# A change to a kernel

A Trainium2 kernel in raw Bass. Each change is traced through the code before it is run; then its result is given, and at the end why.

## The inputs

From the reference program:

~~~python
D_MODEL = 1024
BATCH = 1
SEQ = 128
DEPTH = 2
DEC_BATCH = 1
DEC_SEQ = 512
PAST_LEN = 128
GRID_W = 64
HEAD_DIM = 64
A_HEADS = 8
A_KV_HEADS = 2
B_HEADS = 8
NA_ROWS = 8
NA_COLS = 16
Q_BLOCK = 128
ROPE_THETA = 10000.0
D_INNER = 2 * D_MODEL
SSD_HEAD_DIM = 64
SSD_HEADS = D_INNER // SSD_HEAD_DIM
SSD_GROUPS = 4
SSD_STATE = 128
SSD_CONV = 5
SSD_CHUNK = 128
D_FF = 2816
N_MOD = 9
N_ATTN_LAYERS = (DEPTH + 1) // 2
N_SSD_LAYERS = DEPTH // 2
EPS = 1e-6
A_Q = A_HEADS * HEAD_DIM
A_KV = A_KV_HEADS * HEAD_DIM
B_W = B_HEADS * HEAD_DIM
ATTN_IN = A_Q + 2 * A_KV + 3 * B_W
ATTN_OUT = A_Q + B_W
SSD_BC = SSD_GROUPS * SSD_STATE
SSD_CONV_DIM = D_INNER + 2 * SSD_BC
SSD_IN = D_INNER + SSD_CONV_DIM + 2 * SSD_HEADS
kernel_name = "hybrid_flow_gqa_natten_ssd_macaron"
~~~

The reference program's inputs, by name, type and shape:

~~~text
x_prompt: float32 [1, 128, 1024]
x_sample: float32 [1, 512, 1024]
cache_attn_k: float32 [1, 1, 128, 2, 64]
cache_attn_v: float32 [1, 1, 128, 2, 64]
cache_na_k: float32 [1, 1, 128, 8, 64]
cache_na_v: float32 [1, 1, 128, 8, 64]
state_ssd_fwd: float32 [1, 1, 32, 64, 128]
state_ssd_bwd: float32 [1, 1, 32, 64, 128]
c: float32 [1, 1024]
c_ctx: float32 [1024]
w_mod: float32 [2, 1024, 9216]
b_mod: float32 [2, 9216]
norm_pre: float32 [2, 3, 1024]
norm_post: float32 [2, 3, 1024]
ffn_w_gate: float32 [2, 2, 1024, 2816]
ffn_w_up: float32 [2, 2, 1024, 2816]
ffn_w_down: float32 [2, 2, 2816, 1024]
attn_w_in: float32 [1, 1024, 2304]
attn_w_out: float32 [1, 1024, 1024]
attn_q_norm: float32 [1, 64]
attn_k_norm: float32 [1, 64]
na_rpb: float32 [1, 8, 15, 31]
ssd_w_in: float32 [1, 1024, 5184]
ssd_conv_w: float32 [1, 5, 3072]
ssd_conv_b: float32 [1, 3072]
ssd_dt_bias: float32 [1, 64]
ssd_a_log: float32 [1, 2, 32]
ssd_d: float32 [1, 32]
ssd_norm: float32 [1, 2048]
ssd_w_out: float32 [1, 2048, 1024]
~~~

## The kernel

This version passes the check below. Parts that the changes do not touch are left out, as marked.

~~~python
import concourse.bass as bass
from concourse import mybir
from contextlib import ExitStack
import numpy as np
F32 = mybir.dt.float32
F32R = mybir.dt.float32r
ACT = mybir.ActivationFunctionType
ALU = mybir.AluOpType
AXX = mybir.AxisListType.X
D = 1024
KD = D // 128
CTX, LAT = 128, 512
T = CTX + LAT
# ... lines 14 to 22 left out
HD = 64
BLK = T // 128
ZT, XT, BCT = 16, 16, 8
# ... lines 26 to 39 left out
def phases_of(s):
# ... lines 41 to 48 left out
    return [Phase("sz", s, AHEAD, KD, "F", "sz", freer="act"), Phase("sdt", s, 1, KD, "M", "sdt"),
            Phase("szB", s, ZT - AHEAD, KD, "M", "sz", AHEAD, freer="act"), Phase("sx", s, XT + BCT, KD, "M", "sx"),
            Phase("soutA", s, KD, KD, "M", "soutA"),
            Phase("soutB", s, KD, KD, "L", "soutB")]
def units_of(phases):
    units = []
    for p in phases:
# ... lines 56 to 63 left out
        else:
            order = [*range(XT, p.N), *range(XT)] if p.name == "sx" else range(p.N)
# ... lines 66 to 75 left out
        u.before = [tenant[b] for b in u.banks if b in tenant]
# ... lines 77 to 99 left out
GROUPS, GH = 4, 8
LATE = (4, 3, 2)
PREPASS = [(j, g) for g in range(GROUPS) for j in LATE]
ITEMS = [(j, g) for j in range(BLK) for g in range(GROUPS)]
STATES = [(j, g, 1) for j, g in PREPASS] + [(j, g, w) for j, g in ITEMS for w in ((0, 1) if j == 0 else (0,) if j < BLK - 1 else ())]
# ... lines 105 to 123 left out
        job.before = []
# ... lines 125 to 130 left out
def build(nc, d, subs):
# ... lines 132 to 147 left out
    with ctx:
# ... lines 149 to 190 left out
        vt = at("vt", [128, BLK, 128], 55296)
# ... lines 192 to 206 left out
        xs = at("xs", [128, XT + BCT, T], 0)
# ... lines 208 to 212 left out
        dtt = at("dtt", [128, BLK, 64], 83968)
        da = at("da", [128, BLK, 64], 85248)
        wdt = at("wdt", [128, 2, BLK, 32], 86528)
        cd = at("cd", [128, BLK, 64], 87808)
        dtr = at("dtr", [128, T], 89088)
        cw = at("cw", [128, 24, 6], 91648)
        svec = at("svec", [128, 2 * XT + 64 + 1], 92224)
        dvec, gvec, arow, dtb = svec[:, 0:XT], svec[:, XT:2 * XT], svec[:, 32:96], svec[:, 96:97]
# ... lines 221 to 226 left out
        ec = at("ec", [128, 2, BLK, 32], 89088)
        lndt = at("lndt", [128, BLK, 64], 90368)
        cols_a = mflat[:, 0:1280].rearrange("p (j r) -> p j r", j=BLK)
        cols_d = nbuf[:, T:3 * T].rearrange("p (j r) -> p j r", j=BLK)
# ... lines 231 to 242 left out
        xtok = nbuf[:, 0:1024].rearrange("p (b c) -> p b c", b=2)
        ssq = nbuf[:, 1024:1024 + T]
        rflat = raw[:, :, :].rearrange("p a b -> p (a b)")
        xw = rflat[:, 0:1024].rearrange("p (b c) -> p b c", b=2)
# ... lines 247 to 252 left out
        P = ctx.enter_context(nc.psum_tensor("P", [128, 8, 512], F32))
# ... lines 254 to 337 left out
        wdt_done = sem("wdt_done")
# ... lines 339 to 344 left out
        x_cp = sem("x_cp")
        b_tr = sem("b_tr")
        b_cp = sem("b_cp")
        cb_done = sem("cb_done")
        xw_done = sem("xw_done")
        s_sum = sem("s_sum")
        s_done = sem("s_done")
# ... lines 352 to 354 left out
        m_done = sem("m_done")
# ... lines 356 to 380 left out
        def chunk(j):
            return slice(128 * j, 128 * j + 128)
# ... lines 383 to 393 left out
        def y_bank(i):
            return 7 if ITEMS[i][0] == BLK - 1 and i % 2 else 6
# ... lines 396 to 434 left out
        def _(sp):
# ... lines 436 to 484 left out
            def ssd_states(p):
# ... lines 486 to 491 left out
                for i, (j, g) in enumerate(ITEMS):
                    if i >= 2:
                        sp.wait_ge(y_done, i - 1)
                    sp.dma_start(zin[:, i % 2, :, :], d["zspill"][4 * g:4 * g + 4][:, :, chunk(j)].rearrange("f p t -> p f t")).then_inc(z_back[i % 2], 16)
                    if 1 <= i <= GROUPS:
                        for w in range(2):
                            k = 2 * (i - 1) + w
                            sp.wait_ge(s_done, len(PREPASS) + k + 1)
                            sp.dma_start(d["s_ctx"][w][:, 512 * (i - 1):512 * i], so[:, k % 4, :]).then_inc(st_out[k % 4], 16)
                sp.wait_ge(y_done, len(ITEMS))
# ... lines 502 to 528 left out
        def _(pool):
            G = nc.gpsimd
            def add_square(kind, s, h, k):
                i = added_before(kind, s) + ADDED[kind].index(k)
# ... lines 533 to 537 left out
            def blocks(j, t):
                n = 2 * j + t
                if n == 0:
                    pool.wait_ge(rows_done, 2)
                    pool.wait_ge(unit_done, by_name["soutA", 4].u0)
                    pool.wait_ge(xs_done, XT + BCT + 2)
                if n >= 2:
                    pool.wait_ge(seg_done, 2 * (GROUPS * (j - 1) + 2 * t + 2))
                G.tensor_tensor(rk[t].rearrange("p (h l) -> p h l", h=GH), bc_mid(rk_rows[:, t, chunk(j)], GH), bc_last(hmask, 128),
# ... lines 547 to 551 left out
            def offs(i):
                pool.wait_ge(offm_done, i - GROUPS + 1)
                G.tensor_tensor(toff[:, i % 2, 0:512], toff[:, i % 2, 0:512], toff[:, i % 2, 512:1024], ALU.add).then_inc(off_sum, 1)
            def squares(i):
                j, g = ITEMS[i]
# ... lines 557 to 559 left out
                if g == 0:
                    G.tensor_tensor(ssq[:, chunk(j)], sq4[:, 0:128], sq4[:, 128:256], ALU.add).then_inc(g_add, 1)
                else:
# ... lines 563 to 565 left out
                    G.tensor_tensor(ssq[:, chunk(j)], ssq[:, chunk(j)], sq4[:, 0:128], ALU.add).then_inc(g_add, 1)
            def scan():
                blocks(0, 0)
                blocks(0, 1)
                for i in range(-1, len(ITEMS)):
                    nxt = i + 1
                    if nxt < len(ITEMS):
                        both(nxt, 0)
                        if ITEMS[nxt][0]:
# ... lines 575 to 578 left out
                    if nxt < len(ITEMS):
                        j, g = ITEMS[nxt]
                        if g % 2 and j + 1 < BLK:
                            blocks(j + 1, g // 2)
                squares(len(ITEMS) - 1)
# ... lines 584 to 607 left out
        def _(act):
# ... lines 609 to 614 left out
            def square(kind, s, h, k):
# ... lines 616 to 621 left out
                elif k - 2 in ADDED[kind]:
                    act.wait_ge(ssq_add[h], added_before(kind, s) + ADDED[kind].index(k - 2) + 1)
                elif k - 2 in DIRECT[kind]:
                    act.wait_ge(sq_sum[h], direct_before(kind, s) + DIRECT[kind].index(k - 2) + 1)
                src = x if kind == PRE else ft
                nc.scalar.square(sq_slot(h, k), half(src[:, k, :], h)).then_inc(sq_done[h], 1)
            def post_factor(s, k):
                act.wait_ge(fac_ready, 2 * s + 2)
                act.wait_ge(sq_done[0], KD * norm_no(POST, s) + k + 1)
                for c, t0, t1 in SIDES[0]:
                    ins = nc.scalar.activation(ft[:, k, t0:t1], ft[:, k, t0:t1], ACT.Identity, scale=gp[:, k, c:c + 1])
                ins.then_inc(fac_done, 1)
            def root(kind, s, h):
# ... lines 635 to 638 left out
                else:
                    act.wait_ge(tot_done[h], n)
                    act.wait_ge(consts, 1)
                    nc.scalar.activation(rb[:, h, :], norm_total(kind, s, h), ACT.Ln, bias=eps[:, 0:1], scale=1.0 / D).then_inc(lg_done[h], 1)
                act.wait_ge(lg_done[h], n)
                nc.scalar.activation(rb[:, h, :], rb[:, h, :], ACT.Exp, scale=-0.5).then_inc(rb_ready[h], 1)
# ... lines 645 to 683 left out
            def head_root(k):
# ... lines 685 to 688 left out
                nc.scalar.activation(two(r), P[:, 6:8, 0:C], ACT.Ln, bias=eps[:, 0:1], scale=1.0 / HD).then_inc(hq_log, 1)
                act.wait_ge(hq_log, k + 1)
                nc.scalar.activation(r, r, ACT.Exp, scale=-0.5).then_inc(hq_root, 1)
# ... lines 692 to 700 left out
            def exps(job):
# ... lines 702 to 704 left out
                for h in range(2):
                    act.wait_ge(nm_done, maxima(job, h))
                    nc.scalar.activation(pb[:, i % 2, h, 0:job.n], score(job)[:, h, :], ACT.Exp, bias=st[:, 1, q, h:h + 1],
                                         scale=1.0 if job.kind[0] == "n" else HD ** -0.5,
                                         accum_out=st[:, 2, q, h:h + 1]).then_inc(p_done, 1)
            def shares(job):
                i, q = job.i, job.i % 4
                act.wait_ge(rc_done, i - 15)
                for h in range(2):
                    p = pb[:, i % 2, h, 0:job.n]
                    nc.scalar.activation(p, p, ACT.Copy, scale=st[:, 3, q, h:h + 1]).then_inc(pn_done, 1)
# ... lines 716 to 736 left out
                for i in range(len(jobs) + 1):
                    if i and jobs[i - 1].kind != "gl":
                        shares(jobs[i - 1])
                    if i < len(jobs):
                        exps(jobs[i])
                        if jobs[i].kind == "nl" and jobs[i].b == 3 and jobs[i].t < 2:
                            load_bias(jobs[i].t + 2)
                    if i:
                        turn(jobs[i - 1])
            def convolved(u):
                q, n = u.u - u.p.u0, u.n
                b = q % 2
                if n == 20:
                    for i in range(4):
                        act.wait_ge(z_out[i], 16 * len(z_units[i::4]))
                act.wait_ge(conv_done, q + 3)
                nc.scalar.activation(xs[:, n, 0:CTX], cv[:, b, 0:CTX], ACT.Silu)
                nc.scalar.activation(xs[:, n, CTX:T], cv[:, b, CTX + 4:T + 4], ACT.Silu).then_inc(xs_done, 1)
            def decays(m):
                A = nc.scalar.activation
                if m == 0:
                    act.wait_ge(sp_dve, 1)
                    A(ex[0:64, :], neg[0:64, :], ACT.Exp).then_inc(sp_act, 1)
                    act.wait_ge(sp_dve, 2)
                    A(sp_ln[0:64, :], up[0:64, :], ACT.Ln).then_inc(sp_act, 1)
                    act.wait_ge(ssd_in, 64)
                    A(arow, arow, ACT.Exp).then_inc(sp_act, 1)
                    nc.scalar.copy(identr, ident)
                    nc.scalar.copy(tmaskr, tmask)
                if m == 2:
                    act.wait_ge(dt_floor, 1)
                    A(lndt[:, :, :], lndt[:, :, :], ACT.Ln).then_inc(ln_done, 1)
                if m == 3:
                    act.wait_ge(dec_sum, 1)
                    A(wdt[:, :, :, :], P[:, 6, 0:320].rearrange("p (w j h) -> p w j h", w=2, j=BLK), ACT.Exp).then_inc(dec_exp, 1)
                    A(cd[:, :, :], P[:, 7, 0:320].rearrange("p (j h) -> p j h", j=BLK), ACT.Exp).then_inc(dec_exp, 1)
                if m == 4:
                    act.wait_ge(dec_sum, 2)
                    A(ec[:, :, :, :], P[:, 6, 0:320].rearrange("p (w j h) -> p w j h", w=2, j=BLK), ACT.Exp).then_inc(dec_exp, 1)
                if m in (5, 6):
                    act.wait_ge(rows_sum, m - 4)
                    if m == 6:
                        act.wait_ge(rows_done, 1)
                    nc.scalar.copy(hi_rows.bitcast(F32R), flat(3)[:, 0:T]).then_inc(rows_hi, 1)
            def scan():
                A = nc.scalar.activation
                act.wait_ge(xs_done, XT + BCT + 2)
                for g in range(GROUPS):
                    act.wait_ge(b_tr, g + 1)
                    if g:
                        act.wait_ge(s_sum, len(LATE) * g)
                    nc.scalar.copy(btok[:, 0:128 * len(LATE)], P[:, 5, 0:128 * len(LATE)]).then_inc(b_cp, 1)
                def tokens_of(j):
                    act.wait_ge(b_tr, GROUPS + j + 1)
                    act.wait_ge(s_sum, sum(1 for x in STATES[len(PREPASS):] if x[0] < j) + len(PREPASS))
                    nc.scalar.copy(btok[:, :], P[:, 7, :]).then_inc(b_cp, 1)
                def exps(i, hf):
                    act.wait_ge(seg_done, 2 * i + hf + 1)
                    if i >= 2:
                        act.wait_ge(diag_done, i - 1)
                    A(em[:, i % 2, 512 * hf:512 * hf + 512], P[:, 0, :], ACT.Exp).then_inc(e_done, 1)
# ... lines 798 to 803 stand in the diff
                    if i:
                        act.wait_ge(g_add, i)
                    nc.scalar.square(sq4[:, :].rearrange("p (q l) -> p q l", q=4), xs[:, 4 * g:4 * g + 4, chunk(j)]).then_inc(g_sq, 1)
                for i in range(-1, len(ITEMS)):
                    nxt = i + 1
                    if nxt < len(ITEMS):
                        act.wait_ge(x_tr, len(PREPASS) + nxt + 1)
                        if nxt >= 2:
                            act.wait_ge(diag_done, nxt - 1)
                            act.wait_ge(xw_done, max(n for n, x in enumerate(STATES) if n >= len(PREPASS) and x[0:2] <= ITEMS[nxt - 2]) + 1)
                        nc.scalar.copy(xtok[:, nxt % 2, :], P[:, 2, :]).then_inc(x_cp, 1)
                        exps(nxt, 0)
# ... lines 816 to 824 stand in the diff
                    nc.scalar.copy((xh if f < KD else yh)[:, f % KD, :], xs[:, f, :]).then_inc(y_high, 1)
                for f in range(KD):
                    high_y(f)
                square_y(len(ITEMS) - 1)
                for f in range(KD, ZT):
                    high_y(f)
            for c in range(2):
                for q in range(2):
                    act.wait_ge(cond_spread, 2 * c + q + 1)
                    nc.scalar.activation(sc[c][:, 512 * q:512 * q + 512], P[:, 2 * c + q, :], ACT.Silu).then_inc(silu_c, 1)
                if c == 0:
                    act.wait_ge(cols_in, 16)
                    nc.scalar.activation(cond_cols[:, :, :], cond_cols[:, :, :], ACT.Silu).then_inc(cols_silu, 1)
            for h in range(2):
                act.wait_ge(x_in[h], 16)
                for k in range(KD):
                    square(PRE, 0, h, k)
            root(PRE, 0, 0)
            root(PRE, 0, 1)
            high(units[0])
            for q in range(2):
                act.wait_ge(scale_sum, 1)
                nc.scalar.copy(scale_rows[0:2, 512 * q:512 * q + 512], P[0:2, 4 + q, :]).then_inc(scale_cp, 1)
            high(units[1])
            for k in range(KD):
                shifted(0, 0, k)
                if k == KD - 3:
                    high(units[2])
            for u in units:
                p, s = u.p, u.p.s
                if 2 < u.u + 2 < len(units):
                    high(units[u.u + 2])
                where, i = u.place
                if p.name == "ain" and not where:
                    prepare(i - AHEAD)
                if where == "L0" and i:
                    post_square(s, 0, units[p.u0 + i - 1], i - 1)
                    post_factor(s, i - 1)
                if where == "L1":
                    window0(s, i, (p.name, s))
                if where == "F0" and not s and i in FIRST_NORMED:
                    shifted(0, 1, FIRST_NORMED[i])
                if where == "F0" and s:
                    last = phases_of(s - 1)[-1].name
                    window1(s, i, (last, s - 1))
                if s == 2 and p.name == "guA" and u.u == p.u0 + 2 * AHEAD:
                    act.wait_ge(sc_in, 32)
                    for c in range(2):
                        nc.scalar.activation(sc[c][:, :], sc[c][:, :], ACT.Silu).then_inc(silu_c, 1)
                if p.name in ("guA", "guB") and u.n % 2 == 0:
                    if u.event >= 2:
                        act.wait_ge(hh_done, u.event - 1)
                    act.wait_ge(unit_done, u.u + 1)
                    nc.scalar.activation(tokens(sg[:, u.event % 2, :], u), acc(u), ACT.Silu).then_inc(sg_done, 1)
                elif p.name == "sx":
                    q, n = u.u - p.u0, u.n
                    b = q % 2
                    act.wait_ge(unit_done, u.u + 1)
                    act.wait_ge(conv_done, q + 1)
                    nc.scalar.copy(pad[:, b, 2:2 + CTX], acc(u)[:, 0, 0:CTX])
# ... lines 885 to 890 left out
                elif p.name in ("sz", "szB"):
                    if p.name == "szB":
                        decays(u.n)
                    i, n = z_units.index(u), p.w0 + u.n
# ... lines 895 to 901 left out
                    nc.scalar.activation(z, z, ACT.Copy, scale=gvec[:, n:n + 1]).then_inc(z_scaled, 1)
# ... lines 903 to 914 left out
        def _(dve):
# ... lines 916 to 929 left out
            def update(s, h, pair):
                dve.wait_ge(rb_ready[h], norm_no(POST, s) + 1)
                k = 2 * pair
                scale = rb[:, h, :]
                f2 = ft[:, k:k + 2, C * h:C * h + C]
                if h == 0:
                    dve.wait_ge(fac_done, KD * s + k + 2)
                    me(V.tensor_tensor(f2, f2, bc_mid(scale, 2), ALU.mult))
                else:
                    dve.wait_ge(fac_ready, 2 * s + 2)
                    for j in (k, k + 1):
                        me(V.scalar_tensor_tensor(half(ft[:, j, :], h), half(ft[:, j, :], h), gp[:, j, 1:2], scale,
# ... lines 942 to 984 left out
            def mod_tile(t):
# ... lines 986 to 992 left out
                products = first_products[:, :] if t < KD else nbuf[:, 0:D]
                for c in range(2):
                    if t == 0:
                        dve.wait_ge(silu_c, 2 * c + 2)
                    V.scalar_tensor_tensor(products if c == 0 else w, w, 1.0, sc[c][:, :], ALU.mult, ALU.mult,
# ... lines 998 to 1012 left out
            def prepare(i):
# ... lines 1014 to 1017 left out
                if i == 6:
                    dve.wait_ge(va_tr, 1)
                    V.tensor_copy(vt[:, :, :], flat(3)[:, 0:T].rearrange("p (b c) -> p b c", b=BLK)).then_inc(at_free, 1)
            def front(job):
# ... lines 1022 to 1030 left out
                factor = -1.0 if job.kind[0] == "n" else -HD ** -0.5
# ... lines 1032 to 1073 left out
            def decays(m):
# ... lines 1075 to 1100 left out
                if m == 2:
                    dve.wait_ge(dt_tr, 1)
                    me(V.tensor_copy(dtt[:, :, :], P[:, 7, 0:320].rearrange("p (j h) -> p j h", j=BLK)))
# ... lines 1104 to 1106 left out
                    V.scalar_tensor_tensor(da[:, :, :], dtt[:, :, :], -1.0, bc_mid(arow, BLK), ALU.mult, ALU.mult).then_inc(da_done, 1)
# ... lines 1108 to 1110 left out
                if m == 3:
                    dve.wait_ge(ln_done, 1)
                    for src, dst in ((da, cols_a), (lndt, cols_d)):
                        rows = dst.rearrange("p j (g w k h) -> p j g w k h", g=GROUPS, w=2, k=4)
                        heads = src[:, :, :].rearrange("p j (w g h) -> p j w g h", w=2, g=GROUPS)
                        for w in range(2):
                            for k in range(4):
                                if src is da or k >= 2:
                                    ins = V.tensor_scalar(rows[:, :, :, w, k, :], heads[:, :, w, :, :],
                                                          -1.0 if src is da and k >= 2 else 1.0, None, ALU.mult)
                    ins.then_inc(cols_done, 1)
                    dve.wait_ge(dec_exp, 2)
                    for w in range(2):
                        ins = V.tensor_tensor(wdt[:, w, :, :], wdt[:, w, :, :], dtt[:, :, 32 * w:32 * w + 32], ALU.mult)
                    ins.then_inc(wdt_done, 1)
                if m in (5, 6):
                    t = m - 5
                    rows, hi = rk_rows[:, t, :], hi_rows
                    dve.wait_ge(rows_hi, t + 1)
                    me(V.tensor_scalar(rows, flat(3)[:, 0:T], kmask[:, 0:1], None, ALU.mult))
                    me.wait()
                    me(V.scalar_tensor_tensor(rows, hi, kmask[:, 1:2], rows, ALU.mult, ALU.add))
                    me.wait()
                    me(V.tensor_scalar(lk[:, t, :], rows, kmask[:, 2:3], kmask[:, 3:4], ALU.mult, ALU.add))
                    me.wait()
                    V.tensor_scalar(rows, rows, kmask[:, 3:4], kmask[:, 2:3], ALU.mult, ALU.add).then_inc(rows_done, 1)
            def scan():
                heads = lambda ap: ap.rearrange("p (h q) -> p h q", h=GH)
                def weighted(n, src):
                    j, g, w = STATES[n]
                    if n >= 2:
                        dve.wait_ge(s_sum, n - 1)
                    V.tensor_tensor(heads(xw[:, n % 2, :]), heads(src), bc_last(wdt[:, w, j, GH * g:GH * g + GH], HD),
                                    ALU.mult).then_inc(xw_done, 1)
                def take(n):
                    j, g, w = STATES[n]
                    cols = slice(512 * g, 512 * g + 512)
                    dve.wait_ge(s_sum, n + 1)
                    if j == 0:
                        k = n - len(PREPASS)
                        if k >= 4:
                            dve.wait_ge(st_out[k % 4], 16)
                        V.tensor_copy(so[:, k % 4, :], P[:, 4 if n % 2 else 7, :]).then_inc(s_done, 1)
                        return
                    decay = bc_last(cd[:, j, 32 * w + GH * g:32 * w + GH * g + GH], HD)
                    if w == 0:
                        src = dst = sf[:, cols]
                        bank = 7
                    else:
                        src, dst = sbw[:, j - 1, cols], sbw[:, j - 2, cols]
                        bank = 4 if n % 2 else 7
                    dve.wait_ge(s_done, n) if n else None
                    me(V.tensor_tensor(heads(dst), heads(src), decay, ALU.mult))
                    me.wait()
                    V.tensor_tensor(dst, dst, P[:, bank, :], ALU.add).then_inc(s_done, 1)
                dve.wait_ge(lo_done, by_name["soutA", 4].u0 + 2)
                dve.wait_ge(wdt_done, 1)
                for q in range(len(PREPASS) + 1):
                    if q < len(PREPASS):
                        dve.wait_ge(x_tr, q + 1)
                        weighted(q, P[:, 6 if q % 2 else 2, :])
                    if q:
                        if q == 1:
                            dve.wait_ge(st_in, 32)
                        take(q - 1)
# ... lines 1176 to 1182 stand in the diff
                    j, g = ITEMS[i]
                    dve.wait_ge(diag_done, i + 1)
                    for q in range(4):
                        y = xs[:, 4 * g + q, chunk(j)]
                        ins = V.scalar_tensor_tensor(y, y, dvec[:, 4 * g + q:4 * g + q + 1], P[:, y_bank(i), 128 * q:128 * q + 128], ALU.mult, ALU.add)
                    ins.then_inc(y_evac, 1)
                    dve.wait_ge(y_evac, i + 1)
                    dve.wait_ge(z_back[i % 2], 16 * (i // 2 + 1))
                    y = xs[:, 4 * g:4 * g + 4, chunk(j)]
                    V.tensor_tensor(y, y, zin[:, i % 2, :, :], ALU.mult).then_inc(y_done, 1)
                def takes(i):
                    for n, x in enumerate(STATES):
                        if n >= len(PREPASS) and x[0:2] == ITEMS[i]:
                            if x[0]:
                                dve.wait_ge(off_done, i - GROUPS + 1)
                            take(n)
                def low_y(f):
                    h, l = (xh, xl) if f < KD else (yh, yl)
                    k = f % KD
                    dve.wait_ge(y_high, f + 1)
                    if f >= KD:
                        dve.wait_ge(y_split, f - KD + 1)
                    V.tensor_tensor(l[:, k, :], xs[:, f, :], h[:, k, :].bitcast(F32), ALU.subtract).then_inc(y_split, 1)
                for i in range(-1, len(ITEMS)):
                    nxt = i + 1
                    if 0 <= i < GROUPS:
                        takes(i)
                    if nxt < len(ITEMS):
                        j, g = ITEMS[nxt]
                        if j:
                            if nxt < GROUPS + 2:
                                for k in range(2):
                                    dve.wait_ge(st_out[2 * (nxt % 2) + k], 32)
                            if nxt >= GROUPS + 2:
                                dve.wait_ge(diag_done, nxt - 1)
                            dve.wait_ge(off_done, nxt - GROUPS + 1)
                            V.tensor_tensor(toff[:, nxt % 2, :].rearrange("p (w h q) -> p w h q", w=2, h=GH),
                                            P[:, 4:6, :].rearrange("p w (h q) -> p w h q", h=GH),
                                            ec[:, :, j, GH * g:GH * g + GH].rearrange("p w (h o) -> p w h o", o=1).to_broadcast([128, 2, GH, HD]),
# ... lines 1222 to 1228 stand in the diff
                    if i >= GROUPS:
                        takes(i)
                    if i == len(ITEMS) - 1:
                        for f in range(KD):
                            low_y(f)
                    if i >= 0:
                        take_y(i)
                for f in range(KD, ZT):
                    low_y(f)
            def gated_floor():
                dve.wait_ge(g_tot, 1)
                V.tensor_scalar(ey[:, :, :], P[:, 6:8, 0:C], EPS / (128 * ZT), EPS * EPS,
                                ALU.mult, ALU.add).then_inc(g_eps, 1)
            for t in range(KD - 1):
                mod_tile(t)
            low(units[0])
            mod_tile(KD - 1)
            low(units[1])
            dve.wait_ge(in_sem, 16 * 4)
            for h in range(2):
                dve.wait_ge(x_in[h], 16)
            def with_bias(lo, n):
                dve.wait_ge(mod_mac, made(lo + n))
                me(V.tensor_tensor(mod[:, lo:lo + n, :], mod[:, lo:lo + n, :], bmod[:, lo:lo + n, :], ALU.add))
                me.wait()
            def pre_factor(s):
                m0 = SHIFT[s]
                if s:
                    with_bias(m0, 2 * KD)
                else:
                    with_bias(0, KD)
                    dve.wait_ge(scale_tr, 1)
                    me(V.tensor_tensor(mod[:, KD:2 * KD, :], P[:, 3, 0:2 * KD].rearrange("p (t c) -> p t c", c=2), bmod[:, KD:2 * KD, :], ALU.add))
                    me.wait()
                V.scalar_tensor_tensor(ga[:, :, :], mod[:, m0 + KD:m0 + 2 * KD, :], 1.0, npre[:, s, :, :],
                                       ALU.add, ALU.mult).then_inc(fac_ready, 1)
            def post_factor(s):
                m0 = SHIFT[s] + 2 * KD
                with_bias(m0, KD)
                V.scalar_tensor_tensor(gp[:, :, :], mod[:, m0:m0 + KD, :], 1.0 if s % 3 == 1 else 0.5, npost[:, s, :, :],
                                       ALU.mult, ALU.mult).then_inc(fac_ready, 1)
            pre_factor(0)
            for k in range(KD):
                normed(0, 0, k)
                if k:
                    lows(0, 0, k - 1)
                if k == KD - 2:
                    low(units[2])
            lows(0, 0, KD - 1)
            for u in units:
                p, s, n = u.p, u.p.s, u.n
                where, i = u.place
                if where == "L0" and i == 0:
                    post_factor(s)
                    if s < last_sub:
                        pre_factor(s + 1)
                if where == "L1":
                    window0(s, i)
                if where == "F0" and s:
                    window1(s, i)
# ... lines 1289 to 1320 left out
                elif p.name == "ain":
                    if n < 6:
                        ins = V.tensor_copy(tokens(pt[:, n, :], u), acc(u))
                    else:
                        factor = HD ** -0.5 if n < 10 else 1.0
# ... lines 1326 to 1371 left out
        def _(pe):
# ... lines 1373 to 1401 left out
            def first_units(us):
                for u in us:
                    pe.wait_ge(lo_done, u.u + 1)
                for k in range(KD):
                    pe.wait_ge(xn_ready[0], k + 1)
                    for u in us:
                        ins = products(u, k, xh, xl)
                        if k == KD - 1:
                            ins.then_inc(unit_done, 1)
            def products(u, k, rh, rl):
                for w, m in ((wh, rh), (wh, rl), (wl, rh)):
                    for i, h in enumerate(u.hs):
                        ins = nc.tensor.matmul(P[:, u.banks[i], 0:C], w[:, u.u % SPLITS, k * 128:(k + 1) * 128],
                                               m[:, k, C * h:C * h + C],
                                               start=(k == 0 and w is wh and m is rh),
                                               stop=(k == u.p.nk - 1 and w is wl))
                return ins
            def unit(u):
# ... lines 1420 to 1424 left out
                for k in range(p.nk):
# ... lines 1426 to 1450 left out
                    ins = products(u, k, rh, rl)
# ... lines 1452 to 1533 left out
            def prepare(i, tenth, s):
# ... lines 1535 to 1546 left out
                if tenth == 0 and i == 6:
                    pe.wait_ge(at_free, 5)
                    for b in range(BLK):
                        ins = nc.tensor.transpose(flat(3)[:, 128 * b:128 * b + 128], pt[:, 5, 128 * b:128 * b + 128], ident)
                    ins.then_inc(va_tr, 1)
            mm = nc.tensor.matmul
            def decays(place, s):
                if place == (2, 0):
                    pe.wait_ge(sp_dve, 3)
                    pe.wait_ge(xn_ready[1], KD * (s + 1))
                    for j in range(BLK):
                        ins = nc.tensor.transpose(P[:, 7, 64 * j:64 * j + 64], dtr[0:64, chunk(j)], ident[0:64, 0:64])
                    ins.then_inc(dt_tr, 1)
                if place == (3, 0):
                    pe.wait_ge(da_done, 1)
                    for w in range(2):
                        mm(P[:, 6, 160 * w:160 * w + 160].rearrange("p (j h) -> p j h", j=BLK), tri[:, 2 + w, :],
                           da[:, :, 32 * w:32 * w + 32], start=True, stop=True)
                    mm(P[:, 7, 0:320], ones[:, :], da[:, :, :].rearrange("p j h -> p (j h)"), start=True, stop=True).then_inc(dec_sum, 1)
                if place == (4, 0):
                    pe.wait_ge(dec_exp, 2)
                    for w in range(2):
                        ins = mm(P[:, 6, 160 * w:160 * w + 160].rearrange("p (j h) -> p j h", j=BLK), tri[:, w, :],
                                 da[:, :, 32 * w:32 * w + 32], start=True, stop=True)
                    ins.then_inc(dec_sum, 1)
                if place in ((5, 0), (6, 5)):
                    t = place[0] - 5
                    pe.wait_ge(cols_done, 1)
                    if t == 0:
                        pe.wait_ge(dec_exp, 3)
                    else:
                        pe.wait_ge(rows_done, 1)
                    for j in range(BLK):
                        for r in range(4):
                            c = 128 * t + 32 * r
                            rows = flat(3)[32 * r:32 * r + 32, chunk(j)]
                            mm(rows, cols_d[:, j, c:c + 32], ident, start=True, stop=False)
                            ins = mm(rows, cols_a[:, j, c:c + 32], tri[:, r % 2, :], start=False, stop=True)
                    ins.then_inc(rows_sum, 1)
            def scan(last):
                pe.wait_ge(freed["dve"], last.freed)
                pe.wait_ge(rows_done, 2)
                def turn_x(j, g, bank):
                    for q in range(4):
                        ins = nc.tensor.transpose(P[:, bank, 128 * q:128 * q + 128], xs[:, 4 * g + q, chunk(j)], ident)
                    ins.then_inc(x_tr, 1)
                def turn_b(j, bank):
                    for g in range(GROUPS):
                        ins = nc.tensor.transpose(P[:, bank, 128 * g:128 * g + 128], xs[:, XT + g, chunk(j)], ident)
                    ins.then_inc(b_tr, 1)
                def state(n, bank):
                    j, g, w = STATES[n]
                    pe.wait_ge(xw_done, n + 1)
                    c = LATE.index(j) if n < len(PREPASS) else g
                    mm(P[:, bank, :], btok[:, 128 * c:128 * c + 128], xw[:, n % 2, :], start=True, stop=True).then_inc(s_sum, 1)
                def turn_late(g):
                    for c, j in enumerate(LATE):
                        ins = nc.tensor.transpose(P[:, 5, 128 * c:128 * c + 128], xs[:, XT + g, chunk(j)], ident)
                    ins.then_inc(b_tr, 1)
                for q in range(len(PREPASS) + 1):
                    if q < len(PREPASS):
                        j, g = PREPASS[q]
                        pe.wait_ge(xs_done, BCT + 4 * g + 4 + 2)
                        if q >= 2:
                            pe.wait_ge(xw_done, q - 1)
                        turn_x(j, g, 6 if q % 2 else 2)
                        if q == 0:
                            turn_late(0)
                    if q:
                        pe.wait_ge(b_cp, (q - 1) // len(LATE) + 1)
                        if q >= 3:
                            pe.wait_ge(s_done, q - 2)
# ... lines 1619 to 1630 stand in the diff
                    pe.wait_ge(rk_done, 2 * j + t + 1)
                    if i or hf:
                        pe.wait_ge(e_done, 2 * (2 * i + hf))
                    for w in range(2):
                        r = 64 * (g % 2) + 32 * w
                        mm(P[:, w, :], lk[r:r + 32, t, chunk(j)], rk[t][r:r + 32, 512 * hf:512 * hf + 512], start=True, stop=False)
                    for w in range(2):
                        ins = mm(P[:, w, :].rearrange("p (h l) -> p h l", h=4), identr, bc_mid(tmaskr[:, w, :], 4),
                                 start=False, stop=True)
                    ins.then_inc(seg_done, 1)
                def states_of(i):
                    j, g = ITEMS[i]
                    for n, x in enumerate(STATES):
                        if n >= len(PREPASS) and x[0:2] == (j, g):
                            pe.wait_ge(b_cp, GROUPS + j + 1)
                            pe.wait_ge(s_done, n - 1 if j == 0 else n)
                            state(n, 4 if j == 0 and n % 2 else 7)
                for i in range(-1, len(ITEMS)):
                    nxt = i + 1
                    if 0 <= i < GROUPS:
                        states_of(i)
                    if nxt < len(ITEMS):
                        j, g = ITEMS[nxt]
                        if nxt == 0:
                            pe.wait_ge(xw_done, len(PREPASS))
# ... lines 1656 to 1663 stand in the diff
                                pe.wait_ge(s_done, len(PREPASS) + 2 * GROUPS)
                            else:
                                pe.wait_ge(offm_done, nxt - GROUPS)
                            pe.wait_ge(st_in, 32)
                            if j >= 2:
                                pe.wait_ge(s_done, nxt + GROUPS + len(PREPASS) - 3)
                            for w in range(2):
# ... lines 1671 to 1676 stand in the diff
                        if j:
                            states_of(i)
                        pe.wait_ge(m_done, 2 * i + 2)
                        pe.wait_ge(x_cp, i + 1)
                        if i:
                            pe.wait_ge(y_evac, i - 1 if y_bank(i) != y_bank(i - 1) and i >= 2 else i)
                        if j:
                            pe.wait_ge(off_sum, i - GROUPS + 1)
                        for q in range(4):
                            pair = [(P[64 * v:64 * v + 64, y_bank(i), 128 * q:128 * q + 128], 2 * q + v) for v in range(2)]
                            for out, h in pair:
                                ins = mm(out, xtok[:, i % 2, 64 * h:64 * h + 64], em[:, i % 2, 128 * h:128 * h + 128], start=True, stop=(j == 0))
                            if j:
# ... lines 1690 to 1699 stand in the diff
                    ins = mm(P[:, 6 + h, 0:C], ones[:, :], ssq[:, C * h:C * h + C], start=True, stop=True)
                ins.then_inc(g_tot, 1)
            def scale(k):
                pe.wait_ge(scale_in[k], 16)
                for b in range(2):
                    ins = mm(P[0:2, 4 + b, :], cond_cols[:, k, :], wscale[:, k, 512 * b:512 * b + 512], start=(k == 0), stop=(k == KD - 1))
                if k == KD - 1:
                    ins.then_inc(scale_sum, 1)
            pe.wait_ge(rows_in, 16)
            for q in range(4):
                mm(P[:, q, :], ones[0:1, :], cond_rows[0:1, 512 * q:512 * q + 512], start=True, stop=True).then_inc(cond_spread, 1)
            pe.wait_ge(cols_silu, 1)
            scale(0)
            for h in range(2):
                for k in range(KD):
                    total(PRE, 0, h, k)
                scale(h + 1)
            for k in range(3, KD):
                scale(k)
            pe.wait_ge(scale_cp, 2)
            pe.wait_ge(in_sem, 16 * 4)
            pe.wait_ge(silu_c, 4)
            for t in range(KD):
                ins = mm(P[:, 3, 2 * t:2 * t + 2], scale_rows[0:2, 128 * t:128 * t + 128], ident[0:2, 0:2], start=True, stop=True)
            ins.then_inc(scale_tr, 1)
            first_units(units[0:2])
            for u in units:
                if u.u >= 2:
                    unit(u)
                if u.p.name == "ain" and u.u == u.p.u1 - 1:
                    attention(u.p)
                if u.p.name == "sx" and u.u == u.p.u1 - 1:
                    scan(u)
            total(POST, last_sub, 1, KD - 1)
def constants():
    i = np.arange(128)
    rot = np.zeros((128, 128), np.float32)
    for o in range(0, 128, 32):
        for q in range(16):
            rot[o + 16 + q, o + q] = -1.0
            rot[o + q, o + 16 + q] = 1.0
    return np.concatenate([np.eye(128), (i[:, None] // 64 == i[None] // 64), rot], 1).astype(np.float32)
def rotary_tables():
    t = np.arange(LAT, dtype=np.int32)
    inv = (1.0 / (np.float32(10000.0) ** (np.arange(16, dtype=np.float32) / np.float32(16)))).astype(np.float32)
    f = np.arange(128)
    pos = np.where((f[:, None] % 64) < 32, t[None] // 64, t[None] % 64).astype(np.float32)
    ang = (pos * inv[f % 16][:, None]).astype(np.float32)
    return np.stack([np.cos(ang), np.sin(ang)], 1).astype(np.float32)
def neighbourhood_tables(rpb):
    r, c = np.arange(8), np.arange(16)
    out = np.full((HEADS, 16, 8, 3, 32, 8), NEG, np.float32)
    for w, (q0, k0) in enumerate(((0, 0), (16, 8), (48, 32))):
        first = np.clip(q0 + c - 8, 0, 48)
        for i in range(16):
            for j in range(32):
                if first[i] <= k0 + j < first[i] + 16:
                    dc = k0 + j - q0 - i + 15
                    out[:, i, :, w, j, :] = rpb[:, r[None, :] - r[:, None] + 7, dc]
    return out.reshape(4, 2, 128, 3, 256).transpose(0, 2, 1, 3, 4).reshape(4, 128, 6 * 256)
def kernel(**inp):
# ... lines 1761 to 1769 left out
    I = {k: np.asarray(v) for k, v in inp.items()}
# ... lines 1771 to 1792 left out
    pair = lambda a: a.reshape(2, 4, HD, -1).transpose(1, 0, 2, 3).reshape(8 * HD, -1)
# ... lines 1794 to 1802 left out
    cdim = 128 * (XT + BCT)
# ... lines 1804 to 1809 left out
    put("cw", conv.reshape(6, XT + BCT, 128).transpose(2, 1, 0))
    per_tile = lambda a: a.reshape(XT, 128).T
    put("svec", np.concatenate([per_tile(np.repeat(I["ssd_d"][0], HD)), per_tile(I["ssd_norm"][0]),
# ... lines 1813 to 1829 left out
    cut = lambda a, h: a.reshape(1, 1, CTX, h, HD)
    out = (y[None, :CTX], y[None, CTX:], cut(kv[:, 0:128], 2), cut(kv[:, 128:256], 2), cut(kv[:, 256:768], 8),
           cut(kv[:, 768:1280], 8))
    return out + tuple(r["s_ctx_d"][w].T.reshape(1, 1, 32, HD, 128) for w in range(2))
SUBS = (0, 1, 2, 3, 4, 5)
~~~

## The check

Each version is built for the chip and then run in the instruction-level simulator with its race detector on. The run must end, and the outputs must be finite and agree with the reference within bounds. A version can fail by a data race, a semaphore race, a deadlock, NaN or inf, wrong values, a read of memory that it has not written, or a refusal by the build. The simulator fills memory that was never written with NaN and refuses most reads of bytes that still belong to an earlier tile.

## Change 1, to the kernel above

~~~diff
--- before.py
+++ after.py
@@ -798,6 +798,15 @@
                     if i or hf:
                         act.wait_ge(em_add, 2 * i + hf)
                     A(eb, P[:, 1, :], ACT.Exp).then_inc(e_done, 1)
+                def weighted(i):
+                    j, g = ITEMS[i]
+                    n = STATES.index((j, g, 0))
+                    act.wait_ge(x_cp, i + 1)
+                    act.wait_ge(wdt_done, 1)
+                    act.wait_ge(s_sum, n - 1)
+                    for q in range(GH):
+                        ins = A(xw[:, n % 2, HD * q:HD * q + HD], xtok[:, i % 2, HD * q:HD * q + HD], ACT.Copy, scale=wdt[:, 0, j, GH * g + q:GH * g + q + 1])
+                    ins.then_inc(xw_done, 1)
                 def square_y(i):
                     j, g = ITEMS[i]
                     act.wait_ge(y_done, i + 1)
@@ -816,9 +825,13 @@
                     if i >= 1:
                         square_y(i - 1)
                     if nxt < len(ITEMS):
+                        if i > 0 and ITEMS[i][1] == 0 and ITEMS[i][0] < BLK - 1:
+                            tokens_of(ITEMS[i][0])
+                        if 0 < ITEMS[nxt][0] < BLK - 1:
+                            weighted(nxt)
                         exps(nxt, 1)
-                        if ITEMS[nxt][1] == 0 and ITEMS[nxt][0] < BLK - 1:
-                            tokens_of(ITEMS[nxt][0])
+                        if nxt == 0:
+                            tokens_of(0)
                 def high_y(f):
                     act.wait_ge(y_done, GROUPS * (BLK - 1) + f // 4 + 1)
                     act.wait_ge(off_done, len(ITEMS) - GROUPS)
@@ -1176,7 +1189,7 @@
                 def products(i, hf):
                     j, g = ITEMS[i]
                     dve.wait_ge(em_add, 2 * i + hf + 1)
-                    dve.wait_ge(cb_done, j + 1)
+                    dve.wait_ge(cb_done, i + 1)
                     m = em[:, i % 2, 512 * hf:512 * hf + 512].rearrange("p (h l) -> p h l", h=4)
                     V.tensor_tensor(m, m, bc_mid(P[:, 3, 128 * g:128 * g + 128], 4), ALU.mult).then_inc(m_done, 1)
                 def take_y(i):
@@ -1222,7 +1235,7 @@
                                             ALU.mult).then_inc(offm_done, 1)
                         products(nxt, 0)
                         for n, x in enumerate(STATES):
-                            if n >= len(PREPASS) and x[0:2] == (j, g):
+                            if n >= len(PREPASS) and x[0:2] == (j, g) and j == 0:
                                 dve.wait_ge(x_cp, nxt + 1)
                                 weighted(n, xtok[:, nxt % 2, :])
                         products(nxt, 1)
@@ -1619,12 +1632,11 @@
                         state(q - 1, 7 if q % 2 else 4)
                         if q % len(LATE) == 0 and q < len(PREPASS):
                             turn_late(PREPASS[q][1])
-                def products(j):
+                def products(i):
+                    j, g = ITEMS[i]
                     if j:
-                        pe.wait_ge(m_done, 2 * GROUPS * j)
-                    for g in range(GROUPS):
-                        ins = mm(P[:, 3, 128 * g:128 * g + 128], xs[:, XT + g, chunk(j)], xs[:, XT + 4 + g, chunk(j)], start=True, stop=True)
-                    ins.then_inc(cb_done, 1)
+                        pe.wait_ge(m_done, 2 * (i - GROUPS + 1))
+                    mm(P[:, 3, 128 * g:128 * g + 128], xs[:, XT + g, chunk(j)], xs[:, XT + 4 + g, chunk(j)], start=True, stop=True).then_inc(cb_done, 1)
                 def segments(i, hf):
                     j, g = ITEMS[i]
                     t = g // 2
@@ -1656,8 +1668,7 @@
                         else:
                             pe.wait_ge(x_cp, nxt)
                         turn_x(j, g, 2)
-                        if g == 0:
-                            products(j)
+                        products(nxt)
                         segments(nxt, 0)
                         if j:
                             if nxt == GROUPS:
@@ -1671,6 +1682,10 @@
                                 ins = mm(P[:, 4 + w, :], xs[:, XT + 4 + g, chunk(j)], (sf if w == 0 else sbw[:, j - 1, :])[:, 512 * g:512 * g + 512],
                                          start=True, stop=True)
                             ins.then_inc(off_done, 1)
+                        if i > 0 and ITEMS[i][1] == 0 and ITEMS[i][0] < BLK - 1:
+                            j = ITEMS[i][0]
+                            pe.wait_ge(s_done, len(PREPASS) + sum(1 for x in STATES[len(PREPASS):] if x[0] < j))
+                            turn_b(j, 7)
                         segments(nxt, 1)
                     if i >= 0:
                         j, g = ITEMS[i]
@@ -1690,10 +1705,9 @@
                                 for out, h in pair:
                                     ins = mm(out, toff[:, i % 2, 64 * h:64 * h + 64], ident, start=False, stop=True)
                         ins.then_inc(diag_done, 1)
-                    if nxt < len(ITEMS) and ITEMS[nxt][1] == 0 and ITEMS[nxt][0] < BLK - 1:
-                        j = ITEMS[nxt][0]
-                        pe.wait_ge(s_done, len(PREPASS) + sum(1 for x in STATES[len(PREPASS):] if x[0] < j))
-                        turn_b(j, 7)
+                    if nxt == 0:
+                        pe.wait_ge(s_done, len(PREPASS))
+                        turn_b(0, 7)
             def gated_totals():
                 pe.wait_ge(g_add, len(ITEMS))
                 for h in range(2):
~~~

### Trace

1. The hunks.
- 798: new ACT `weighted(i)`. It writes `xw[:, n % 2]` from `xtok` and `wdt`, waits on `x_cp`, `wdt_done` and `s_sum`, and increments `xw_done`.
- 816: ACT `tokens_of(j)` (bank 7 to `btok`, `b_cp`) moves one trip later, ahead of `exps(nxt, 1)`. `weighted(nxt)` is called for j = 1..3.
- 1176: the DVE `products` wait becomes `cb_done >= i + 1`.
- 1222: DVE `weighted` remains for j = 0 only.
- 1619 and 1656: PE `products` becomes one matmul per item into bank 3, columns 128g, waiting on `m_done >= 2(i - 3)`.
- 1671 and 1690: `turn_b(j, 7)` moves to trip i = 4j, before `segments(nxt, 1)`. For j = 0 it stays at nxt = 0.

2. Numbers. PREPASS is n = 0..11. The states of j = 0 are n = 12..19. Item i = 4..15 has n = i + 16, so n = 20..31. Items 16..19 have no state. `y_bank` is 7 for items 17 and 19.

3. Is bank 3 overwritten while DVE still reads the same columns? PE `products(i)` writes columns 128g. Their previous reader is DVE `products(i - 4, 0/1)`, which brings `m_done` to 2(i - 4) + 2 = 2(i - 3). For i = 4 that is 2, and for i = 19 it is 32, so the new wait matches. DVE reads item i after `cb_done >= i + 1`, with 20 increments in all. Each matmul has `start=True, stop=True`, so the cleared written-bits alter no data.

4. Does the write meet a read of other columns of bank 3? The Trainium skill, PSUM — Partial Sum Buffer, states that two engines on one bank and quadrant collide even on disjoint columns. The old wait `2 * GROUPS * j` covered every earlier read of the bank, and the new one covers only the reads up to item i - 4.

The PE order in trip i = nxt - 1 is `x_cp >= nxt`, `turn_x`, `products(nxt)`. The diagonal part of trip nxt - 2 waited on `m_done >= 2(nxt - 2) + 2`, so the reads up to item nxt - 2 have ended. The reads of item nxt - 1 are awaited by `pe.wait_ge(m_done, 2 * i + 2)`, which comes later in the trip than `products(nxt)`.

First trip, nxt = 1, j = 0: there is no `m_done` wait. PE waits on `x_cp >= 1` and writes `P[:, 3, 128:256]` on 128 partitions. DVE `products(0, 0)` and `products(0, 1)` read `P[:, 3, 0:128]` after `em_add >= 1`, `em_add >= 2` and `cb_done >= 1`. ACT increments `x_cp` to 1 before `exps(0, 0)`, so that wait says nothing about DVE. The `s_done` waits in `turn_b(0, 7)` (12) and `states_of(0)` (11 and 12) concern prepass takes, which precede those products on DVE.

However, `states_of(0)` runs first in trip 0. `state(13)` waits on `xw_done >= 14`, given by DVE `weighted(13)`, which is issued after `products(0, 0)` and before `products(0, 1)`. So `products(0, 1)` is unordered against PE `products(1)`. Both follow shortly after `weighted(13)`. `products(0, 1)` waits for `em_add >= 2`.

Middle trip, nxt = 6: the wait is `m_done >= 6`, with 10 inherited from the diagonal of item 4. DVE `products(5, 1)` (`m_done` 12) reads columns 128:256 while PE writes 256:384, and nothing printed orders the two. This is a bank conflict, not a same-byte race, and it recurs on every trip.

5. Who increments `xw_done`, and in which order? DVE gives 1..20 and ACT gives 21..32. ACT `weighted(4)` has n = 20 and waits on `s_sum >= 19`, which is `state(18)`, itself behind `xw_done >= 19`. DVE `weighted(19)` must increment before ACT does, or `state(19)` waiting for 20 could be met by the wrong increment.

`weighted(4)` sits in ACT trip i = 3, after `square_y(2)`, which waits on `y_done >= 3`. On DVE, `take_y(2)` ends trip 2, after `weighted(18)`, `weighted(19)` and `products(3, 1)` in the same trip. The wait `x_cp >= 5` does not add to this. The Trainium skill, PSUM — Partial Sum Buffer, describes the DVE queue as strict FIFO, and two other DVE instructions with waits lie in between. `square_y(2)` therefore puts ACT behind `weighted(19)`, and the handover holds.

6. `xw` and `xtok` slots. `weighted` for n writes slot n % 2 after `s_sum >= n - 1`, which means `state(n - 2)` has completed. That matches the DVE version. `x_cp >= i + 1` covers ACT's own copy into `xtok`. The overwrite at nxt waits on `xw_done` for item nxt - 2. For nxt = 6 the count is 21, incremented by ACT's own `weighted(4)` in trip 3. For nxt = 18 and 19 the count is 32, already issued. `wdt` is written under `wdt_done`, which ACT waits for. The scale is a `[128, 1]` fp32 SBUF pointer, a form used elsewhere in the kernel.

7. Deadlock around the moved `turn_b`. In PE trip 4, `turn_b(1)` waits on `s_done >= 20`. `takes(3)` opens DVE trip 3 and needs `s_sum >= 20` from PE trip 3, so the wait is met.

In ACT trip 4, `tokens_of(1)` waits on `b_tr >= 6` and `s_sum >= 20`. Then `weighted(5)` (n = 21) waits on `s_sum >= 20`, which is already met. `exps(5, 1)` follows and needs `segments(5, 1)`, which waits on `e_done` from `exps(5, 0)`. PE `states_of(4)` then waits on `b_cp >= 6`, `s_done >= 20` and `xw_done >= 21`, all of which can be supplied.

In PE trip 8, `turn_b(2)` waits on `s_done >= 24`, which is `take(23)` at the end of DVE trip 7. That needs `state(23)` from PE trip 7, `off_done >= 4` and DVE `products(8, 1)`, which rests on PE and ACT trip 7. Before `tokens_of(2)`, ACT `square_y(7)` needs `take_y(7)`, also from trip 7. Trip 12 has the same shape with `s_done >= 28`. No cycle appears.

8. Bank 7 and `btok`. `turn_b(j)` writes bank 7 after the last take of chunk j - 1. `state(4j + 16)` overwrites it only after `b_cp >= 5 + j`. `btok` is rewritten after `s_sum` covers all earlier states (20, 24, 28). The last take from bank 7, n = 31, belongs to item 15. The diagonal of item 17 waits on `y_evac >= 16`, from `take_y(15)`, which DVE issues after `takes(15)`. That order is unchanged.

9. Values. `xs[:, XT + g]` and `xs[:, XT + 4 + g]` are not modified in the scan before `products(19)`. ACT `weighted` forms the same product per head, with w = 0 and column `GH * g + q`.

10. Weighing. The semaphore counts, the `xw_done` handover and the moved transposes all close on printed lines. What remains is step 4: from nxt = 1 on, the PE write to bank 3 has no order against the DVE read of the previous item's columns in the same bank and quadrants. The `em_add` producer and part of the PE trip are left out, and the printed lines give no such order. If the detector works by bytes only, the version would pass, since `m_done >= 2 * (i - GROUPS + 1)` closes the same-byte hazard. By the bank rule the forecast is a PSUM bank conflict, first between PE `products(1)` and DVE `products(0, 1)`.

Verdict before the run: it fails with a data race (chance of passing: 30 in 100).

### Result

The version failed with a data race.

~~~text
PsumBankConflict: PSUM bank conflict (core 0): DVE READ(P) and the earlier PE WRITE(P) both use PSUM bank 3, partitions 0-31, and nothing orders them: the earlier instruction is PE instruction #13774 and engine DVE is only synchronized with PE instructions through #13763.
Prior Instruction I-27031 :  PE Matmult out=[dt.float32@P_set+1664:[[4096, 128], [1, 128]]] in=[dt.float32@xs_75_set+13440:[[15360, 128], [1, 128]], dt.float32@xs_75_set+10880:[[15360, 128], [1, 128]]] start_tensor_calc=True stop_tensor_calc=True tile_size=(128, 128) tile_position=(0, 0)  update:S[cb_done]++1
Current Instruction I-10359 : DVE TensorTensor wait:S[cb_done]>=1 out=[dt.float32@mraw_set+512:[[2048, 128], [1, 512]]] in=[dt.float32@mraw_set+512:[[2048, 128], [1, 512]], dt.float32@P_set+1536:[[4096, 128], [0, 4], [1, 128]]] op=AluOpType.mult  update:S[m_done]++1
~~~

## Trying a fix

Step 4 found it. P+1664 is bank 3, column 128: PE `products(1)`, instruction #13774. The DVE read at P+1536 behind `cb_done>=1` is `products(0, 1)`, synchronized only through #13763. Each write must follow every earlier bank read; the diagonal's existing `m_done >= 2 * i + 2` supplies that.

~~~diff
--- before.py
+++ after.py
@@ -1635,6 +1635,4 @@
                 def products(i):
                     j, g = ITEMS[i]
-                    if j:
-                        pe.wait_ge(m_done, 2 * (i - GROUPS + 1))
                     mm(P[:, 3, 128 * g:128 * g + 128], xs[:, XT + g, chunk(j)], xs[:, XT + 4 + g, chunk(j)], start=True, stop=True).then_inc(cb_done, 1)
                 def segments(i, hf):
@@ -1669,5 +1667,6 @@
                             pe.wait_ge(x_cp, nxt)
                         turn_x(j, g, 2)
-                        products(nxt)
+                        if nxt == 0:
+                            products(nxt)
                         segments(nxt, 0)
                         if j:
@@ -1693,4 +1692,6 @@
                             states_of(i)
                         pe.wait_ge(m_done, 2 * i + 2)
+                        if nxt < len(ITEMS):
+                            products(nxt)
                         pe.wait_ge(x_cp, i + 1)
                         if i:
~~~

Each bank 3 write now follows all reads through item `nxt - 1`, and `cb_done` holds the next reads behind it. The count stays 20. The waits ahead of the moved matmul rest on earlier DVE trips or on ACT's `tokens_of` in the same trip, so no cycle appears. The final `high_y` follows `y_done >= 19`, hence item 19's product. The remaining risk is a hidden fault in the two-engine `xw_done` handover or the moved transposes. Chance of passing: 83 in 100.

The patched version passed the check.

The patched version passes: with each bank 3 write of the scan after the first behind `m_done >= 2 * i + 2`, no conflict is reported; it was not run on a chip. The patch cures the fault and keeps one matmul per item, giving up only its place ahead of `segments(nxt, 0)`. The forecast's list of waits ahead of it is incomplete: `pe.wait_ge(e_done, 2 * (2 * i + hf))` in `segments(nxt, 1)` rests on ACT `exps(nxt, 0)` in the same trip, and at nxt = 4 `pe.wait_ge(s_done, len(PREPASS) + 2 * GROUPS)` rests on DVE `takes(3)`, which opens the same trip. Other waits rest on earlier ACT trips (`x_cp`, and `xw_done` from n = 20 on), and the producer of `rk_done` is in left-out Pool lines.

## Why change 1 failed

The deciding rule is in the message and in the Trainium skill, PSUM — Partial Sum Buffer: two engines on one bank and quadrant collide whatever the columns, with error 1004 and wrong reads. A chip would be harmed whenever the two overlap (not run).

In the original kernel, `pe.wait_ge(m_done, 2 * GROUPS * j)` (every earlier read) and `cb_done >= j + 1` (after all four writes) kept the bank to one engine at a time.

The trace in hindsight. Step 4 decided it and holds: it applied the bank-and-quadrant rule and cleared `products(0, 0)` through `xw_done >= 14`. The result settles the doubt in step 10: the detector works by bank, not "by bytes only". It also shows that the left-out `em_add` producer gives no order. Step 10 is wrong that part of the PE trip is left out: the kernel and the diff together print the whole loop body of PE `scan`. Step 1 is too general on `tokens_of`: the call moves one trip later and ahead of `exps(nxt, 1)` for j = 1..3 only, while `tokens_of(0)` stays after `exps(0, 1)` in its old trip. Steps 4 and 7 rested partly on left-out lines (the producer of `em_add`, and the Pool call of `offs` that raises `off_sum`). Step 5 rested on DVE queue order. The ACT `weighted` and the moved `turn_b` are unchanged in the patched version and pass the simulator there.

To carry over. When a batched PSUM write is split into per-item writes to different columns of one bank, check that each write is ordered, one way or the other, against every read or write of that bank and quadrant by another engine, not only against the accesses to its own columns. Include first-chunk items whose wait is skipped by an `if j:`.
